# A change to a kernel

A Trainium2 kernel in raw Bass. Each change is traced through the code before it is run; then its result is given, and at the end why.

## The inputs

From the reference program:

~~~python
D_MODEL = 1024
BATCH = 1
SEQ = 512
DEPTH = 2
CHUNK = 64
D_HEAD = 64
QBLOCK = 128
ROPE_THETA = 10000.0
EPS = 1e-6
A_HEADS = 4
A_DV = 2 * D_HEAD
B_HEADS = 8
B_LOOKBACK = 8
B_BAND = (B_LOOKBACK + 1) * CHUNK
B_MAX_REL = 256
B_REL_SIZE = CHUNK + B_MAX_REL
C_HEADS = 4
C_DV = 2 * D_HEAD
N_BRANCH = 3
D_FF = 2816
A_QK = A_HEADS * 2 * D_HEAD
A_V = A_HEADS * A_DV
B_QKV = B_HEADS * D_HEAD
C_QK = C_HEADS * D_HEAD
C_V = C_HEADS * C_DV
SPLITS = (A_QK, A_QK, A_V, B_QKV, B_QKV, B_QKV, C_QK, C_QK, C_V, C_V, N_BRANCH * D_MODEL)
IN_COLS = sum(SPLITS)
DEPTH_2 = 1
ATT_HEADS = 8
ATT_HEAD_DIM = 64
ATT_WIDTH = ATT_HEADS * ATT_HEAD_DIM
ATT_PATTERNS = ((128, 1), (512, 4), (2048, 16))
ATT_BLOCK = 128
SSD_HEADS = 8
SSD_HEAD_DIM = 64
SSD_WIDTH = SSD_HEADS * SSD_HEAD_DIM
SSD_GROUPS = 2
SSD_STATE = 128
SSD_CHUNK = 128
SSD_CONV_CH = SSD_WIDTH + 2 * SSD_GROUPS * SSD_STATE
DT_MIN = 0.001
DT_MAX = 0.1
LRU_WIDTH = 512
LRU_BLOCKS = 8
LRU_C = 8.0
CONV_WIDTH = 4
def setup_inputs(seed=0):
    out = dict(first_inputs(seed))
    for name, value in second_inputs(seed + 1).items():
        if name != "x":
            out[name + "_2"] = value
    return out
def setup_inputs(seed=0):
    import zlib
    import numpy as np
    out = dict(_drawn_inputs(seed))
    spreads = {}
    factors = {'ffn1_norm': 3.103,
     'a_q_norm': 4.287,
     'a_k_norm': 4.213,
     'a_lambda_q1': 3.581,
     'a_subln': 9.904,
     'b_q_norm': 8.0,
     'b_k_norm': 8.0,
     'c_out_norm': 5.909,
     'ffn2_norm': 4.622,
     'ssd_conv_b_2': 17.988,
     'ssd_d_2': 37.432,
     'ssd_norm_2': 23.272,
     'lru_ba_2': 200.0,
     'lru_bx_2': 200.0,
     'a_lambda_q2': 3.668,
     'b_rel_bias': 2.902,
     'norm_mix_2': 5.355,
     'ssd_dt_bias_2': 4.889,
     'ssd_a_log_2': 5.742,
     'lru_conv_w_2': 26.016,
     'lru_conv_b_2': 64.0,
     'lru_wa_2': 64.0,
     'lru_wx_2': 41.296,
     'lru_lambda_2': 64.0,
     'norm_ffn_2': 8.0}
    for name, (base, spread) in spreads.items():
        noise = np.random.default_rng([zlib.crc32(name.encode()), seed]).standard_normal(out[name].shape)
        drawn = base * np.exp(spread * noise) if base else spread * noise
        out[name] = __import__('jax').numpy.asarray(drawn.astype(out[name].dtype))
    for name, factor in factors.items():
        out[name] = (out[name] * factor).astype(out[name].dtype)
    return out
~~~

## The kernel

This version passes the check below. Parts that the changes do not touch are left out, as marked.

~~~python
import math
from dataclasses import dataclass, field
import numpy as np
import concourse.bass as bass
from concourse import mybir
from concourse.alu_op_type import AluOpType as ALU
F32 = mybir.dt.float32
F32R = mybir.dt.float32r
ACT = mybir.ActivationFunctionType
P = 128
T = 512
D = 1024
KD = 8
KB = 1024
NEG = -1.0e30
# ... lines 16 to 29 left out
    at, out = 0, {}
# ... lines 31 to 40 left out
VEC, NVEC = vec_layout()
# ... lines 42 to 46 left out
class Steps:
    def __init__(self, nc, name, by=1):
        self.sem, self.by, self.n, self.at, self.counted = nc.alloc_semaphore(name), by, 0, {}, False
    def up(self, *keys):
        self.n += self.by
        for k in keys:
            if self.counted:
                assert self.at[k] == self.n, k
            else:
                assert k not in self.at, k
                self.at[k] = self.n
        return self.sem, self.by
    def sig(self, *keys):
        return self.sem, max(self.at[k] for k in keys) if self.counted else 0
    def total(self):
        return self.sem, max(self.at.values()) if self.counted else 0
# ... lines 63 to 65 left out
    def then_inc(self, sem, by):
        return self
    def wait_ge(self, sem, value):
        return self
# ... lines 70 to 76 left out
        self.engine, self.past = engine, {}
        self.dma_start = engine.dma_start
    def wait_ge(self, sem, value):
        if value > self.past.get(id(sem), 0):
            self.past[id(sem)] = value
            self.engine.wait_ge(sem, value)
# ... lines 83 to 161 left out
    def chunk(self, at, ticks, kt, n, loads, src, pre=(), post=(), gone=(), ext=False):
# ... lines 163 to 165 left out
        before = [self.mix(*x) for x in pre]
# ... lines 167 to 186 left out
    def fill(self, key, at, banks, chunks, need=None):
# ... lines 188 to 216 left out
        cs, at = [], self.now
# ... lines 218 to 221 left out
        banks = [2 * self.side, 2 * self.side + 1, 2 - 2 * self.side, 3 - 2 * self.side]
# ... lines 223 to 248 left out
def plan_ffn(p, st, keep):
    _, _, wd, l, _ = FFN[st]
    at = {}
# ... lines 252 to 258 left out
        at[0, name] = p.now
        p.fill((st, 0, name), p.now, banks, pieces(0, name, 8), need)
    def product(b, name, banks, need=None):
        at[b, name] = p.now
# ... lines 263 to 277 left out
    def down(g, last):
# ... lines 279 to 281 left out
        if last:
            steps = [(kb, m) for kb in range(2) for m in (0, 2, 4)] + [(0, 6), (1, 6)]
            home = {0: (4, 5), 2: (0, 1), 4: (2, 3), 6: (4, 5)}
        else:
            steps = [(kb, q + m) for q in (0, 4) for kb in range(2) for m in (0, 2)]
# ... lines 287 to 316 left out
    at["end"] = p.now
    return at
class Kernel:
    def __init__(self, nc, dram):
        self.nc, self.d = nc, dram
        self.bank = [nc.alloc_psum_tensor(f"bank{i}", [P, T], F32)[:, :] for i in range(8)]
        self.pe, self.act, self.dve = (Steps(nc, f"s_{n}_steps") for n in ("tensor", "scalar", "vector"))
# ... lines 324 to 330 stand in the diff
        for i in range(2):
            self.steps[f"table{i}"] = Steps(nc, f"s_table{i}_landed", 16)
            self.steps[f"swap{i}"] = Steps(nc, f"s_swap{i}_landed", 16)
        self.memory()
        self.layout()
    def sig(self, ref):
        return self.steps[ref[0]].sig(ref[1])
    def sb(self, name, cols, at, dt=F32):
        return self.nc.alloc_sbuf_tensor_at(f"k_{name}", [P, cols], dt, offset=at)[:, :]
    def memory(self):
# ... lines 341 to 349 left out
        hi, lo = sb("xh", 8 * T, xo, F32R), sb("xl", 8 * T, xo + 16 * KB, F32R)
        self.XN = [(tile(hi, i), tile(lo, i)) for i in range(8)]
        at = base + 48 * KB
# ... lines 353 to 357 left out
        self.C = C = sb("const", NCONST, at)
# ... lines 359 to 364 left out
        self.vec = sb("vec", NVEC, ph + 102 * KB)
        self.lamv = sb("lamv", 512, ph + 100 * KB)
# ... lines 367 to 398 left out
        self.XC, self.TAB2 = f("xc2", 4, 82), f("tab2", 2, 90)
# ... lines 400 to 406 stand in the diff
    def x_ready(self, st, k):
        if st == 0:
            return (f"x{k}", "x")
        before = st - 1
# ... lines 411 to 413 left out
        self.at = {}
        p.open_more(-9.0, None)
        for st in range(8):
# ... lines 417 to 424 left out
    def plan_mixer(self, p, st, l):
        at = {"start": p.now}
        out = lambda eng, job: (lambda m: (eng, ("out", st, job, m)))
        turns = lambda job: (lambda m: ("act" if m % 2 == 0 else "dve", ("out", st, job, m)))
        lin = lambda job, c0, n, eng: at.update({job: p.linear((st, job), "w_in", l, 0, KD, c0, n, out(eng, job))})
# ... lines 430 to 433 left out
        for job, c0 in (("bq", 1536), ("bk", 2048)):
# ... lines 435 to 455 left out
        at["end"] = p.now
        return at
    def plan_mixer2(self, p, st):
        at = {"start": p.now}
        turns = lambda job: (lambda m: ("act" if m % 2 == 0 else "dve", ("out", st, job, m)))
        def lin(job, c0, n, eng, name="w_in_2", r0=0, kts=KD):
            at[job] = p.linear((st, job), name, 0, r0, kts, c0, n, lambda m: (eng, ("out", st, job, m)))
        lin("q", 0, 512, "dve")
        lin("k", 512, 512, "act")
        lin("dt", 3072, 128, "dve")
        at["v"] = p.tokens((st, "v"), "w_in_2", 0, 1024, turns("v"))
# ... lines 467 to 479 stand in the diff
    def three(self, e, o, x, c, wh, wl, moving, first, end, ahead, marks):
        xh, xl, kx = x
        a, b = ((wh, wl), (xh, xl)) if moving else ((xh, xl), (wh, wl))
        e.wait_ge(*self.act.sig(("wh", c.i), ("xh",) + kx))
        e.matmul(o, a[0], b[0], start=first, stop=False, skip_group_check=True)
        e.wait_ge(*self.dve.sig(("xl",) + kx))
        if len(ahead) > 1:
            e.wait_ge(*self.sig(ahead[1]))
        if moving:
            e.matmul(o, wh, xl, start=False, stop=False, skip_group_check=True)
# ... lines 490 to 502 left out
    def pe_linear(self, e, groups, x, key):
        t, tile_ = groups[0].at, 0
        for g in groups:
            nt, k0, kts = len(g.banks), 0, sum(c.kt for c in g.chunks)
            for c in g.chunks:
                wh, wl = self.parts(c)
                for m in range(nt):
                    cols = slice(m * P, (m + 1) * P)
                    for k in range(c.kt):
                        yield t
                        t += 1
                        end, last = k0 + k == kts - 1, k == c.kt - 1
# ... lines 515 to 520 left out
    def pe_tokens(self, e, g, x, key):
        t, k0 = g.at, 0
        for c in g.chunks:
            wh, wl = self.parts(c)
            for m in range(4):
                s = slice(m * P, (m + 1) * P)
                for k in range(2):
                    yield t
                    t += 1
                    end = k0 + k == KD - 1
                    xh, xl, kx = x(k0 + k)
# ... lines 532 to 558 left out
    def pe_plain(self, e, st, name, row):
        g = self.p.group[st, 0, name]
        t, w = g.at, BLOCKS[0][1]
        for h, c in enumerate(g.chunks):
            wh, wl = self.parts(c)
            for m in range(4):
                for jj in range(2):
# ... lines 566 to 568 left out
                    end = row == "2" and j == 3
# ... lines 570 to 573 left out
    def pe_down(self, e, st, part, last):
        nf = BLOCKS[2 * part][1] // P
        steps = [(kb, m) for kb in range(2) for m in (0, 2, 4)] + [(0, 6), (1, 6)]
        if not last:
            steps = [(kb, q + m) for q in (0, 4) for kb in range(2) for m in (0, 2)]
        for kb, m0 in steps:
# ... lines 580 to 583 left out
            for m in range(2):
                cols = slice(m * P, (m + 1) * P)
                for k in range(nf):
                    yield t
                    t += 1
                    end, spent = kb == 1 and k == nf - 1, m == 1 and k == nf - 1
# ... lines 590 to 593 left out
    def pe_ffn(self, e, st):
# ... lines 595 to 599 left out
        for b in range(1, NB):
# ... lines 601 to 609 left out
            yield from self.pe_block(e, st, b, "P3", "S4", False)
        yield from self.pe_down(e, st, NB // 2 - 1, True)
    def pe_main(self, e):
        un = lambda st: (lambda k: self.UN[k] + ((st, "u", k),))
        xn = lambda st: (lambda k: self.XN[k] + ((st, "n", k),))
        for st in range(8):
# ... lines 616 to 618 left out
            elif st == 6:
                yield from self.pe_linear(e, at["q"], un(st), (st, "q"))
# ... lines 621 to 627 stand in the diff
                    yield from self.pe_linear(e, at["wo", g], y, (st, "wo", g))
            else:
# ... lines 630 to 649 left out
    def sp_main(self, e):
# ... lines 651 to 653 left out
        for n, (uid, count, free, source) in enumerate(self.p.transfers):
            for k in ahead.get(n, ()):
                e.dma_start(X3[:, k:k + 1, :], x[:, k:k + 1, :]).then_inc(*self.steps[f"x{k}"].up("x"))
# ... lines 657 to 661 left out
            e.dma_start(dst, src).then_inc(*self.steps[f"raw{uid}"].up(count))
        out = self.d["out"].rearrange("(k p) n -> p k n", p=P)
        for k in range(KD):
            e.wait_ge(*self.dve.sig(("y", k)))
            e.dma_start(out[:, k, :], self.X[k]).then_inc(*self.steps["out"].up(k))
        e.wait_ge(*self.steps["out"].here())
# ... lines 668 to 709 left out
        if st not in FFN:
# ... lines 711 to 715 left out
    def act_entry(self, e, st, k):
        s = self.SC[6 + k % 2]
        e.wait_ge(*self.sig(self.x_ready(st, k)))
        if st == 0:
            e.wait_ge(*self.steps["vec"].total())
# ... lines 721 to 772 left out
    def act_ffn_sums(self, e, st, q):
# ... lines 774 to 779 left out
        for name, src, key in (("S3", s, "ss"), ("S2", s, "s2"), ("S1", self.SC[9], "sq_"), ("S4", s, "s4")):
# ... lines 781 to 787 left out
            for i, j in enumerate(two):
                e.activation(self.SX[name][j][0], half(src, i), ACT.Copy).then_inc(*self.act.up(("xh", st, name, j)))
    def dve_ffn_sums(self, e, st, q):
        t = self.ffn_sums_ticks(st, q)
        s, d, qs, two = self.SC[6 + q], self.SC[8], self.SC[9], (2 * q, 2 * q + 1)
        def rests(name, src):
            for i, j in enumerate(two):
                hi, lo = self.SX[name][j]
                e.wait_ge(*self.act.sig(("xh", st, name, j)))
                e.tensor_tensor(lo, half(src, i), hi.bitcast(F32), ALU.subtract).then_inc(*self.dve.up(("xl", st, name, j)))
# ... lines 798 to 805 left out
        for i, j in enumerate(two):
            e.wait_ge(*self.dve.sig(("xl", st, "S3", j)))
# ... lines 808 to 813 left out
        if q:
            e.wait_ge(*self.dve.sig(("xl", st, "S1", 1)))
# ... lines 816 to 821 left out
        for i, j in enumerate(two):
            e.wait_ge(*self.dve.sig(("xl", st, "S1", two[1])))
# ... lines 824 to 840 left out
    def dve_plain(self, e, st):
        for t in range(4):
            yield self.at[st][0, "B22"] + 10.3 + 2 * t
            g = self.p.group[st, 0, "B22"]
            e.wait_ge(*self.pe.sig(("done", st, 0, "B22", t)))
# ... lines 846 to 849 left out
    def turned(self, b):
        if b == 0:
            return [(self.SC[t], ("up", t)) for t in range(4)]
# ... lines 853 to 859 stand in the diff
    def pe_turns(self, e, st, b):
        for q in range(BLOCKS[b][1] // P):
# ... lines 862 to 869 left out
            elif q > 1:
                e.wait_ge(*self.dve.sig(("xl", st, "h") + self.h_key(b, q - 2)))
            elif b:
                nf = BLOCKS[b - 1][1] // P
                back = nf - 2 + q if nf % 2 == 0 else nf - 1 - q
                e.wait_ge(*self.dve.sig(("xl", st, "h") + self.h_key(b - 1, back)))
# ... lines 876 to 879 left out
    def act_turns(self, e, st, b):
        for q in range(BLOCKS[b][1] // P):
# ... lines 882 to 887 left out
            e.activation(self.H[i][0], self.bank[6 + q % 2], ACT.Copy).then_inc(*self.act.up(("xh", st, "h", part, i)))
    def dve_turns(self, e, st, b):
        for q in range(BLOCKS[b][1] // P):
# ... lines 891 to 893 left out
            e.wait_ge(*self.act.sig(("xh", st, "h", part, i)))
            e.tensor_tensor(lo, self.bank[6 + q % 2], hi.bitcast(F32), ALU.subtract).then_inc(*self.dve.up(("xl", st, "h", part, i)))
# ... lines 896 to 898 left out
        w, banks = BLOCKS[b][1], self.p.group[st, b, "P1"].banks
# ... lines 900 to 1017 left out
                e.tensor_tensor(lo, self.SC[7 + (k - 1) % 2], hi.bitcast(F32), ALU.subtract).then_inc(*self.dve.up(("xl", st, "n", k - 1)))
    def qk_tiles(self, st):
        l, at, out = st // 3, self.at[st], []
        sg = 8 * l
        gains = {"aq": self.sm2[:, sg:sg + 1], "ak": self.vc(f"ak_{l}"), "bq": self.sm2[:, sg + 1:sg + 2], "bk": self.vc(f"bk_{l}")}
        for job in ("aq", "ak", "bq", "bk"):
# ... lines 1024 to 1035 left out
        for job, m, i, t, home, bank, gain, sums, s, r, mm_ in self.qk_tiles(st):
# ... lines 1037 to 1048 left out
        for job, m, i, t, home, bank, gain, sums, s, r, mm_ in self.qk_tiles(st):
# ... lines 1050 to 1072 left out
        for job, m, i, t, home, bank, gain, sums, s, r, mm_ in self.qk_tiles(st):
# ... lines 1074 to 1089 left out
        for job in ("cq", "ck"):
# ... lines 1091 to 1094 left out
    def pool_rotate(self, e, st):
        for n, (job, m, i, t, home, s) in enumerate(self.rotations(st)):
# ... lines 1097 to 1105 left out
            for r in range(0, P, 32):
                e.dma_start(s[r:r + 32, :], home[r ^ 32:(r ^ 32) + 32, :]).then_inc(*self.steps[f"swap{i % 2}"].up(("swap", st, job, m, r)))
    def dve_rotate(self, e, st, job, m, i, home, s):
        e.wait_ge(*self.steps[f"swap{i % 2}"].sig(("swap", st, job, m, 96)))
        e.wait_ge(*self.steps["const"].total())
# ... lines 1111 to 1115 left out
        for job, m, i, t, home, s in self.rotations(st):
# ... lines 1117 to 1133 left out
    def attention(self, st, kind):
        at = self.at[st]
        if kind == "a":
            start, end = at["start"] + 82.0, at["phase2"] - 18.0
            ring = lambda i: self.SC[(i // 2) % 4] if i % 2 == 0 else self.SC[4 + (i // 2) % 3]
            q = [(self.QKA[t], self.QKA[4 + t], self.LA[t], self.LA[4 + t]) + self.QKH[t % 2] for t in range(4)]
            ready = [(("dve", ("rot", st, "aq", t)), ("dve", ("rot", st, "ak", t))) for t in range(4)]
            v = lambda h, kt: self.QKA[8 + kt][:, h * P:(h + 1) * P]
            return dict(start=start, step=(end - start) / 37.0, ring=ring, q=q, ready=ready, v=v, dv=P, vjob="av", heads=1,
                        tab=lambda h: (self.TAB[1], ("table1", (st, "mask"))))
        ring = lambda i: self.SC[2 * ((i // 2) % 3) + i % 2]
        if kind == "b":
            start, end = at["phase2"] + 3.0, at["phase3"] - 1.0
            q = [(self.QKB[t], self.QKB[4 + t], self.LB[t], self.LB[4 + t]) + self.QKH[t % 2] for t in range(4)]
            ready = [(("dve", ("qn", st, "bq", t)), ("dve", ("qn", st, "bk", t))) for t in range(4)]
# ... lines 1149 to 1155 stand in the diff
        return dict(start=start, step=(end - start) / 37.0, ring=ring, q=q, ready=ready, v=v, dv=64, vjob="v", heads=2,
                    tab=lambda h: (self.TAB2[h % 2], (f"table{h % 2}", (st, "alibi", h))))
# ... lines 1158 to 1164 stand in the diff
                e.wait_ge(*self.pe.sig(("score", st, kind, 8 * t - 10)))
            elif kind == "b":
                e.wait_ge(*self.pe.sig(("score", st, "a", 30)))
            e.activation(qh, q, ACT.Copy).then_inc(*self.act.up(("qh", st, kind, t)))
            e.activation(kh, k, ACT.Copy).then_inc(*self.act.up(("kh", st, kind, t)))
# ... lines 1170 to 1176 stand in the diff
    def scores(self, e, outs, q, k, qcols, kcols, marks):
        qh, ql = q
        kh, kl = k
        for n, (x, y) in enumerate(((qh, kh), (ql, kh), (qh, kl))):
# ... lines 1181 to 1184 left out
    def pe_attention(self, e, st, kind):
        a = self.attention(st, kind)
# ... lines 1187 to 1326 left out
            e.tensor_tensor(y[t][1], self.bank[7], y[t][0].bitcast(F32), ALU.subtract).then_inc(*self.dve.up(("xl", st, "y", i, t), ("pair", st, kind, t)))
# ... lines 1328 to 1377 left out
        e.tensor_tensor(y[1], r, y[0].bitcast(F32), ALU.subtract).then_inc(*self.dve.up(("xl", st, "y", i, m)))
# ... lines 1379 to 1405 left out
        at = (0, 4 * P, 7 * P, 9 * P)
# ... lines 1407 to 1438 left out
        at = (0, 4 * P, 7 * P, 9 * P)
# ... lines 1440 to 1479 left out
                        e.tensor_tensor(self.MLO[k], dst, self.MHI[k].bitcast(F32), ALU.subtract).then_inc(*self.dve.up(("xl", st, "merged", k)))
# ... lines 1481 to 1488 left out
        for job in ("cq", "ck"):
# ... lines 1490 to 1521 left out
    def pool_tables(self, e, st):
        yield self.at[st]["start"] + 64.5
        e.wait_ge(*self.pe.sig(("done", st, "ak", 3)))
        e.dma_start(self.TAB[1], self.d["maskA"]).then_inc(*self.steps["table1"].up((st, "mask")))
        a = self.attention(st, "b")
        for h in range(8):
# ... lines 1528 to 1533 left out
            e.dma_start(self.TAB[s], self.d["relT"][st // 3, h]).then_inc(*self.steps[f"table{s}"].up((st, "rel", h)))
        r = self.retention_ticks(st)
        for h in range(4):
# ... lines 1537 to 1539 left out
            e.dma_start(self.TAB[s], self.d["decay"][h]).then_inc(*self.steps[f"table{s}"].up((st, "decay", h)))
    def m2_drains(self, st, job, n=1):
        at = self.at[st][job]
# ... lines 1543 to 1562 left out
    def dve_m2_xc(self, e, st):
        for j in range(2):
            for m, t, bank in self.m2_drains(st, ("xc", j)):
                yield t + 0.4
                e.wait_ge(*self.pe.sig(("done", st, ("xc", j), m)))
                self.conv_taps(e, bank, self.XC[2 * j + m], "lcw", "lcb", 2 * j + m, 4, [("out", st, ("xc", j), m)])
    def act_m2_gelu(self, e, st):
        for j in range(2):
            for m, t, bank in self.m2_drains(st, ("gelu", j)):
                yield self.at[st]["gelu", j][0].at + 16.4 + 0.1 * m
                e.wait_ge(*self.pe.sig(("done", st, ("gelu", j), m)))
                self.table(e, "gelu", False)
                e.activation(self.GE[2 * j + m], bank, ACT.Gelu_apprx_tanh).then_inc(*self.act.up(("out", st, ("gelu", j), m)))
# ... lines 1576 to 1587 left out
    def dve_m2_xbc(self, e, st):
        for m, t, bank in self.m2_drains(st, "xbc"):
            yield t + 0.4
            e.wait_ge(*self.pe.sig(("done", st, "xbc", m)))
            self.conv_taps(e, bank, self.CV[m], "cw", "cb", m, 8, [("out", st, "xbc", m)])
    def act_m2_xbc(self, e, st):
        for m, t, bank in self.m2_drains(st, "xbc"):
            yield t + 4.5
            e.wait_ge(*self.dve.sig(("out", st, "xbc", m)))
# ... lines 1597 to 1605 stand in the diff
            yield t + 5.0 * i
            e.wait_ge(*self.dve.sig(("out", st, ("xc", q), 1)))
            e.wait_ge(*self.steps["wb"].total())
# ... lines 1609 to 1615 stand in the diff
    def lru_tiles(self, m):
        i = m % 2
        return self.SC[6 + 2 * i], self.SC[7 + 2 * i], (self.AV[2 * m] if m < 2 else (self.ACC, self.R)[i])
    def act_lru(self, e, st, q):
        t, banks = self.lru_ticks(st, q), self.lru_banks(st, q)
        two = (2 * q, 2 * q + 1)
        sp, nsp = self.sm3[:, 296:300], self.sm3[:, 300:304]
        for i, m in enumerate(two):
# ... lines 1624 to 1626 left out
            if q:
                e.wait_ge(*self.dve.sig(("xl", st, "y", 1, m - 2)))
# ... lines 1629 to 1649 left out
        for m in two:
            r, g, a = self.lru_tiles(m)
            yield t + 20.0 + 3 * (m % 2)
            e.wait_ge(*self.dve.sig(("lru", st, m)))
            y = self.Y2[self.y2(1, m)]
            if m == 3:
                e.wait_ge(*self.pe.sig(("score", st, "m2", 30)))
            e.activation(y[0], r, ACT.Copy).then_inc(*self.act.up(("xh", st, "y", 1, m)))
    def dve_lru(self, e, st, q):
# ... lines 1659 to 1673 left out
        for m in two:
# ... lines 1675 to 1681 left out
            e.wait_ge(*self.act.sig(("out", st, ("gelu", m // 2), m % 2)))
            e.tensor_tensor(r, r, self.GE[m], ALU.mult).then_inc(*self.dve.up(("lru", st, m)))
            yield t + 21.0 + 3 * (m % 2)
            y = self.Y2[self.y2(1, m)]
            e.wait_ge(*self.act.sig(("xh", st, "y", 1, m)))
            e.tensor_tensor(y[1], r, y[0].bitcast(F32), ALU.subtract).then_inc(*self.dve.up(("xl", st, "y", 1, m)))
# ... lines 1688 to 1730 left out
    def dve_steps(self, e, st):
# ... lines 1732 to 1742 left out
        e.tensor_tensor(b3(s["dt"]), b3(b[:, 0:32]), bc8(self.vec[:, c:c + 8]), ALU.add).then_inc(*self.dve.up(("dtb", st)))
# ... lines 1744 to 1757 left out
    def act_steps(self, e, st):
# ... lines 1759 to 1763 left out
        e.activation(self.sm3[:, 256:264], self.vec[:, c:c + 8], ACT.Exp).then_inc(*self.act.up(("av", st)))
        yield t + 27.0
        e.wait_ge(*self.dve.sig(("decraw", st)))
        if self.loaded not in ("natural_log_exp_and_others", "exp_and_others"):
            self.table(e, "exp_and_others")
        e.activation(s["dec"], s["dec"], ACT.Exp).then_inc(*self.act.up(("dec", st)))
        e.activation(self.sm3[:, 264:296], s["tot"], ACT.Exp).then_inc(*self.act.up(("cdec", st)))
    def ssd_ticks(self, st):
        x = self.at[st]["xbc"]
        t = done_tick(x[1], 1)
        u = done_tick(x[3], 1)
# ... lines 1775 to 1782 stand in the diff
    def pe_ssd_setup(self, e, st):
        t = self.ssd_ticks(st)
        for c in range(4):
            yield t["xdt", c]
            b = self.bank[4 + c]
            e.wait_ge(*self.act.sig(("ct", st, 3)))
            e.wait_ge(*self.sig((("dve", ("max", st, "m2", 30)), ("dve", ("max", st, "m2", 31)), ("act", ("pt", st, "m2", 31)),
                                 ("dve", ("pair", st, "m2", 3)))[c]))
# ... lines 1791 to 1793 left out
        for g in range(2):
            yield t["bc", g]
            e.wait_ge(*self.act.sig(("ct", st, 6 + g)))
            e.wait_ge(*self.dve.sig(("xdt", st, 2 * g + 1)))
# ... lines 1798 to 1804 left out
    def pe_ssd_state(self, e, st):
        t = self.ssd_ticks(st)
        for c in range(3):
            yield t["state", c]
            e.wait_ge(*self.dve.sig(("xdc", st, c)))
# ... lines 1810 to 1824 left out
    def dve_ssd_setup(self, e, st):
        t, s = self.ssd_ticks(st), self.ssd_steps()
        r3 = lambda a: a.rearrange("p (h n) -> p h n", h=8)
        for c in range(4):
            yield t["xdt", c] + 0.8
            e.wait_ge(*self.pe.sig(("xT", st, c)))
            e.wait_ge(*self.dve.sig(("dt", st)))
            e.tensor_tensor(r3(self.XDT[c]), r3(self.bank[4 + c]), self.spread(s["dt"], c), ALU.mult).then_inc(*self.dve.up(("xdt", st, c)))
        for c in range(3):
            yield t["state", c] - 1.0
            e.wait_ge(*self.act.sig(("dec", st)))
# ... lines 1836 to 1843 stand in the diff
            if c == 0:
                e.tensor_copy(self.PRV[0], self.bank[7]).then_inc(*self.dve.up(("prev", st, 0)))
# ... lines 1846 to 1848 left out
            e.tensor_tensor(r3(self.PRV[c]), r3(self.PRV[c - 1]), self.spread(self.sm3[:, 264:296], c), ALU.mult).then_inc(*self.dve.up())
            e.wait_ge(*self.dve.here())
            e.tensor_tensor(self.PRV[c], self.PRV[c], self.bank[7], ALU.add).then_inc(*self.dve.up(("prev", st, c)))
# ... lines 1852 to 1854 left out
    def pe_ssd_heads(self, e, st):
        t, s = self.ssd_ticks(st), self.ssd_steps()
        for q in range(4):
            for j in range(2):
                h = 2 * q + j
                yield t["head", q] + 0.5 * j
# ... lines 1861 to 1867 left out
                    i = e.matmul(b[:, c * P:(c + 1) * P], col, self.tri, start=True, stop=True, skip_group_check=True)
                i.then_inc(*self.pe.up(("seg", st, h)))
# ... lines 1870 to 1876 stand in the diff
                e.wait_ge(*self.dve.sig(("lc", st, h)))
                e.wait_ge(*self.dve.sig(("prev", st, 2)))
                for c in range(4):
                    x = slice(c * P, (c + 1) * P)
                    i = e.matmul(o[base:base + 64, x], self.XDT[c][:, h * 64:(h + 1) * 64], L[:, x], start=c == 0, stop=c == 0, skip_group_check=True)
                    if c:
                        i = e.matmul(o[base:base + 64, x], self.PRV[c - 1][:, h * 64:(h + 1) * 64], C[:, x], start=False, stop=True,
                                     skip_group_check=True)
                i.then_inc(*self.pe.up(("y", st, h)))
    def act_ssd_heads(self, e, st):
        t = self.ssd_ticks(st)
        for q in range(4):
            for j in range(2):
# ... lines 1890 to 1892 left out
                e.wait_ge(*self.pe.sig(("seg", st, h)))
# ... lines 1894 to 1902 left out
    def dve_ssd_heads(self, e, st):
        t, s = self.ssd_ticks(st), self.ssd_steps()
        for q in range(4):
            for j in range(2):
# ... lines 1907 to 1910 left out
                e.wait_ge(*self.steps["seg"].total())
                e.wait_ge(*self.dve.sig(("ncs", st)))
                for c in range(4):
                    x = slice(c * P, (c + 1) * P)
                    i = e.scalar_tensor_tensor(out=L[:, x], in0=self.bank[4 + j][:, x], scalar=s["ncs"][:, c * 8 + h:c * 8 + h + 1],
                                               in1=self.SEG[:, x], op0=ALU.add, op1=ALU.add)
                    i.then_inc(*self.dve.up(*([("lmask", st, h)] if c == 3 else [])))
            for j in range(2):
                h = 2 * q + j
                L, C = self.ssd_tiles(h)
                yield t["head", q] + 4.2 + 0.8 * j
                e.wait_ge(*self.act.sig(("ct", st, 6 + h // 4)))
# ... lines 1923 to 1929 stand in the diff
            e.wait_ge(*self.dve.here())
            e.scalar_tensor_tensor(out=x, in0=x, scalar=0.5, in1=self.Z2[q], op0=ALU.mult, op1=ALU.mult).then_inc(*self.dve.up(("yg", st, q)))
    def pe_ssd_norm(self, e, st, g):
        yield self.ssd_ticks(st)["norm", g]
# ... lines 1934 to 1936 left out
    def act_ssd_norm(self, e, st, g):
        t = self.ssd_ticks(st)["norm", g]
        for j in range(2):
# ... lines 1940 to 1948 stand in the diff
        self.table(e, "natural_log_exp_and_others")
        self.act_rstd(e, self.R, self.bank[7], 1.0 / 256, 1, ("srstd", st, g))
        for j in range(2):
            m = 2 * g + j
            yield t + 4.0 + j
            e.wait_ge(*self.dve.sig(("sn", st, m)))
# ... lines 1955 to 1957 left out
            e.activation(y[0], self.CV[m], ACT.Copy).then_inc(*self.act.up(("xh", st, "y", 2, m)))
    def dve_ssd_norm(self, e, st, g):
# ... lines 1960 to 1967 left out
        for j in range(2):
            m = 2 * g + j
            e.scalar_tensor_tensor(out=self.CV[m], in0=self.CV[m], scalar=self.vc("sn", m), in1=self.R, op0=ALU.mult,
                                   op1=ALU.mult).then_inc(*self.dve.up(("sn", st, m)))
        for j in range(2):
# ... lines 1973 to 1975 left out
            e.wait_ge(*self.act.sig(("xh", st, "y", 2, m)))
            e.tensor_tensor(y[1], self.CV[m], y[0].bitcast(F32), ALU.subtract).then_inc(*self.dve.up(("xl", st, "y", 2, m)))
    def dve_m2_out(self, e, st):
        for part in range(3):
            for m in range(KD):
                g = self.at[st]["wo", part][m // 2]
                yield done_tick(g, m % 2) + 0.4
                before = ("dve", ("x", st, part - 1, m)) if part else self.x_ready(st, m)
                self.dve_residual(e, st, part, m, 1.0, ("done", st, "wo", part, m), g.banks[m % 2], before)
# ... lines 1985 to 1987 left out
    def act_m2_out(self, e, st):
        for m in range(KD):
# ... lines 1990 to 2012 stand in the diff
        e.memset(self.WB, 0.0).then_inc(*self.dve.up(("wbzero", st)))
    def table(self, e, name, put=True):
# ... lines 2015 to 2023 left out
    def act_start(self, e):
        yield -20.0
        e.dma_start(self.vec, self.d["vpack"]).then_inc(*self.steps["vec"].up("vec"))
# ... lines 2027 to 2029 left out
    def dve_start(self, e):
# ... lines 2031 to 2034 left out
        for k in range(KD):
            yield -8.8 + 2.0 * (k // 2) + 0.1 * k
            if k == 0:
                e.wait_ge(*self.steps["vec"].total())
                e.wait_ge(*self.pe.sig(("warm", 3)))
            self.dve_entry(e, 0, k)
    def pool_start(self, e):
# ... lines 2042 to 2048 stand in the diff
        self.act_softplus(e, self.sm3[:, 296:300], self.sm3[:, 300:304], ("lamexp",))
# ... lines 2050 to 2053 left out
    def dve_params(self, e):
        c = lambda i: self.sm2[:, i:i + 1]
        yield 4.2
        e.wait_ge(*self.steps["vec"].total())
        for i, n in enumerate(("n1_0", "n2_0", "n1_1", "n2_1", "nf2")):
            c0 = VEC[n][0] + 4
            e.tensor_scalar(self.neg[:, 4 * i:4 * i + 4], self.vec[:, c0:c0 + 4], -1.0, None, ALU.mult).then_inc(*self.dve.up())
        lam = VEC["lam"][0]
        e.tensor_scalar(self.sm3[:, 296:300], self.vec[:, lam:lam + 4], -1.0, None, ALU.mult).then_inc(*self.dve.up(("lamneg",)))
# ... lines 2063 to 2067 left out
            e.tensor_scalar(c(o + 2), self.vc(f"sub_{l}"), 1.0 - lam_init, None, ALU.mult).then_inc(*self.dve.up())
        for l in range(2):
# ... lines 2070 to 2076 stand in the diff
                                   c(o + 5)).then_inc(*self.dve.up(("lamdot", l)))
        yield 24.0
# ... lines 2079 to 2112 left out
        for st in FFN:
            s += [self.pe_ffn_norm(e, st)] + [self.pe_turns(e, st, b) for b in range(NB)]
        for st in (1, 4, 6):
            s.append(self.pe_mixer_norm(e, st))
        for st in (1, 4):
            s += [self.pe_qk(e, st), self.pe_attention(e, st, "a"), self.pe_attention(e, st, "b"), self.pe_heads(e, st, "a"),
                  self.pe_retention(e, st), self.pe_heads(e, st, "c")]
        s += [self.pe_attention(e, 6, "m2"), self.pe_steps(e, 6), self.pe_lru(e, 6, 0), self.pe_lru(e, 6, 1), self.pe_ssd_setup(e, 6),
              self.pe_ssd_state(e, 6), self.pe_ssd_heads(e, 6), self.pe_ssd_norm(e, 6, 0), self.pe_ssd_norm(e, 6, 1)]
# ... lines 2122 to 2126 left out
        for st in FFN:
            s += [self.act_ffn_norm(e, st), self.act_ffn_sums(e, st, 0), self.act_ffn_sums(e, st, 1), self.act_plain(e, st),
                  self.act_blocks(e, st), self.act_downs(e, st)] + [self.act_turns(e, st, b) for b in range(NB)]
        for st in (1, 4):
# ... lines 2131 to 2136 left out
              self.act_attention(e, 6, "m2"), self.act_pairs(e, 6, "m2", 0), self.act_steps(e, 6), self.act_m2_gelu(e, 6),
# ... lines 2138 to 2142 left out
        for st in FFN:
            s += [self.dve_ffn_norm(e, st), self.dve_ffn_sums(e, st, 0), self.dve_ffn_sums(e, st, 1), self.dve_plain(e, st),
                  self.dve_blocks(e, st), self.dve_downs(e, st)] + [self.dve_turns(e, st, b) for b in range(NB)]
        for st in (1, 4):
# ... lines 2147 to 2152 left out
              self.dve_halves(e, 6, "m2"), self.dve_attention(e, 6, "m2"), self.dve_pairs(e, 6, "m2", 0), self.dve_steps(e, 6),
# ... lines 2154 to 2159 left out
        for st in (1, 4):
# ... lines 2161 to 2187 left out
def constants():
# ... lines 2189 to 2208 left out
    alibi = np.stack([np.where(ok, -s * r + np.log(np.maximum(cnt, 1)), NEG) for s in slopes]).astype(f)
    seg = np.tile(np.where(np.arange(P)[None, :] >= p, 0.0, NEG), (1, 4)).astype(f)
# ... lines 2211 to 2214 left out
def host_arrays(inp):
# ... lines 2216 to 2246 left out
    lam = np.concatenate([a[f"a_lambda_{n}"][l] for l in range(2) for n in ("q1", "k1", "q2", "k2")])
# ... lines 2248 to 2264 left out
~~~

## The check

Each version is built for the chip and then run in the instruction-level simulator with its race detector on. The run must end, and the outputs must be finite and agree with the reference within bounds. A version can fail by a data race, a semaphore race, a deadlock, NaN or inf, wrong values, a read of memory that it has not written, or a refusal by the build. The simulator fills memory that was never written with NaN and refuses most reads of bytes that still belong to an earlier tile.

## Change 1, to the kernel above

~~~diff
--- before.py
+++ after.py
@@ -324,7 +324,7 @@
         self.steps = {"pe": self.pe, "act": self.act, "dve": self.dve}
         for i in range(RAW + XRAW):
             self.steps[f"raw{i}"] = Steps(nc, f"s_raw{i}_landed", 16)
-        for n in ("vec", "const", "wb", "seg", "out"):
+        for n in ("vec", "const", "lam", "wb", "seg", "out"):
             self.steps[n] = Steps(nc, f"s_{n}_landed", 16)
         for i in range(KD):
             self.steps[f"x{i}"] = Steps(nc, f"s_x{i}_landed", 16)
@@ -400,7 +400,7 @@
         self.WB = sb("wbd", 8 * P, ph + 94 * KB)
         self.QKH2 = [tuple(f("qkh2", 2, 98, F32R)), tuple(f("qki2", 2, 44, F32R))]
         self.CV, self.XDT, self.BTK, self.CBT = f("cv2", 8, 48), f("xdt", 4, 64), f("btk", 2, 72), f("cbt", 2, 76)
-        self.PRV, self.XDC, self.SEG = f("prv", 3, 80), f("xdc", 1, 86)[0], f("seg", 1, 88)[0]
+        self.PRV, self.XDC, self.SEG = f("prv", 3, 80), f("xdc", 1, 90)[0], f("seg", 1, 92)[0]
     def vc(self, n, i=0):
         c = VEC[n][0] + i
         return self.vec[:, c:c + 1]
@@ -467,13 +467,13 @@
         for j in range(2):
             lin(("gelu", j), 3080 + 256 * j, 256, "act")
             lin(("xc", j), 3592 + 256 * j, 256, "dve")
+        lin("xbc", 2048, 1024, "dve")
         lin("z", 1536, 512, "dve")
-        lin("xbc", 2048, 1024, "dve")
         for g, r0 in enumerate((0, 1024, 512)):
             if g == 2:
                 p.open_more(p.now, ("pe", ("spent", len(p.chunks) - 1)))
             at["wo", g] = p.linear((st, "wo", g), "w_out_2", 0, r0, 4, 0, D, lambda m, g=g: ("dve", ("x", st, g, m)))
-        at["z"][1].need, at["xbc"][1].need = [("act", ("i", st, 1))], [("act", ("i", st, 3))]
+        at["xbc"][1].need, at["wo", 0][0].need = [("act", ("i", st, 1))], [("act", ("i", st, 3))]
         p.drained[4], p.drained[5] = (("dve", ("lmask", st, h)) for h in (6, 7))
         at["end"] = p.now
         return at
@@ -621,7 +621,7 @@
                 yield from self.pe_linear(e, at["k"], xn(st), (st, "k"))
                 yield from self.pe_linear(e, at["dt"], xn(st), (st, "dt"))
                 yield from self.pe_tokens(e, at["v"], xn(st), (st, "v"))
-                for job in (("gelu", 0), ("xc", 0), ("gelu", 1), ("xc", 1), "z", "xbc"):
+                for job in (("gelu", 0), ("xc", 0), ("gelu", 1), ("xc", 1), "xbc", "z"):
                     yield from self.pe_linear(e, at[job], xn(st), (st, job))
                 for g in range(3):
                     y = lambda k, g=g: self.Y2[self.y2(g, k)] + ((st, "y", g, k),)
@@ -853,7 +853,7 @@
         _, u, v, _, _ = self.ffn_tiles(b)
         return [(u[0], ("h", b, 0)), (u[1], ("h", b, 1)), (v[0], ("h", b, 2)), (v[1], ("h", b, 3))]
     def turn_tick(self, st, b, q):
-        return (self.at[st][0, "B22"] + 20.0 if b == 0 else self.at[st][b, "P3"] + 12.0) + 1.6 * q
+        return (self.at[st][0, "B22"] + 30.0 if b == 0 else self.at[st][b, "P3"] + 12.0) + 1.6 * q
     def h_key(self, b, q):
         nf = BLOCKS[b][1] // P
         return b // 2, (b % 2) * nf + q
@@ -1149,7 +1149,7 @@
             v = lambda h, kt: self.QKB[8 + kt][:, h * 64:(h + 1) * 64]
             return dict(start=start, step=(end - start) / 37.0, ring=ring, q=q, ready=ready, v=v, dv=64, vjob="bv", heads=2,
                         tab=lambda h: (self.TAB[h % 2], (f"table{h % 2}", (st, "rel", h))))
-        start, end = at["start"] + 56.0, at["z"][1].at + 12.0
+        start, end = at["start"] + 56.0, at["xbc"][1].at + 8.0
         q = [(self.QK2[t], self.QK2[4 + t], self.L2[t], self.L2[4 + t]) + self.QKH2[t % 2] for t in range(4)]
         ready = [(("dve", ("out", st, "q", t)), ("act", ("out", st, "k", t))) for t in range(4)]
         v = lambda h, kt: self.QK2[8 + kt][:, h * 64:(h + 1) * 64]
@@ -1158,7 +1158,7 @@
     def act_halves(self, e, st, kind):
         a = self.attention(st, kind)
         for t, (q, k, ql, kl, qh, kh) in enumerate(a["q"]):
-            yield a["start"] + (8 * t - 2.5) * a["step"]
+            yield a["start"] + (8 * t - 8.0 if t else -2.5) * a["step"]
             for ref in a["ready"][t]:
                 e.wait_ge(*self.sig(ref))
             if t > 1:
@@ -1170,7 +1170,7 @@
     def dve_halves(self, e, st, kind):
         a = self.attention(st, kind)
         for t, (q, k, ql, kl, qh, kh) in enumerate(a["q"]):
-            yield a["start"] + (8 * t - 2.0) * a["step"]
+            yield a["start"] + (8 * t - 7.5 if t else -2.0) * a["step"]
             e.wait_ge(*self.act.sig(("kh", st, kind, t)))
             e.tensor_tensor(ql, q, qh.bitcast(F32), ALU.subtract).then_inc(*self.dve.up())
             e.tensor_tensor(kl, k, kh.bitcast(F32), ALU.subtract).then_inc(*self.dve.up(("kl", st, kind, t)))
@@ -1597,9 +1597,9 @@
             self.table(e, "silu", False)
             e.activation(self.CV[m], self.CV[m], ACT.Silu).then_inc(*self.act.up(("ct", st, m)))
     def lru_ticks(self, st, q):
-        return self.at[st]["z"][q].at + (2.0 if q == 0 else 18.0)
+        return (self.at[st]["xbc"][0].at if q == 0 else self.at[st]["z"][1].at) + 2.0
     def lru_banks(self, st, q):
-        return self.at[st]["xc", 1][0].banks if q == 0 else self.at[st]["z"][1].banks
+        return self.at[st]["xc", 1][0].banks if q == 0 else self.at[st]["z"][0].banks
     def pe_lru(self, e, st, q):
         t, banks = self.lru_ticks(st, q), self.lru_banks(st, q)
         for i, m in enumerate((2 * q, 2 * q + 1)):
@@ -1609,7 +1609,7 @@
             if i:
                 e.wait_ge(*self.act.sig(("i", st, m - 1)))
             else:
-                e.wait_ge(*self.dve.sig(("out", st, ("xc", 1), 1) if q == 0 else ("out", st, "z", 3)))
+                e.wait_ge(*self.dve.sig(("out", st, ("xc", 1), 1) if q == 0 else ("out", st, "z", 1)))
             e.matmul(self.bank[banks[0]], self.WB[:, m * P:(m + 1) * P], self.XC[m], start=True, stop=True, skip_group_check=True)
             e.matmul(self.bank[banks[1]], self.WB[:, (4 + m) * P:(5 + m) * P], self.XC[m], start=True, stop=True,
                      skip_group_check=True).then_inc(*self.pe.up(("ri", st, m)))
@@ -1775,8 +1775,8 @@
         out = {("xdt", c): t + 8.0 + 3 * c for c in range(4)}
         out.update({("bc", g): u + 6.0 + 1.5 * g for g in range(2)})
         out.update({("state", c): u + 10.0 + 4.5 * c for c in range(3)})
-        out.update({("head", q): u + 14.6 + 7.5 * q for q in range(4)})
-        out.update({("norm", g): out["head", 2 * g + 1] + 13.0 for g in range(2)})
+        out.update({("head", q): u + 38.6 + 7.5 * q for q in range(4)})
+        out.update({("norm", g): out["head", 2 * g + 1] + 16.0 for g in range(2)})
         return out
     def spread(self, a, c):
         return a[:, c * 8:c * 8 + 8].rearrange("p (h o) -> p h o", o=1).broadcast_to([P, 8, 64])
@@ -1836,8 +1836,7 @@
             if c:
                 e.wait_ge(*self.pe.sig(("state", st, c - 1)))
             else:
-                e.wait_ge(*self.act.sig(("xh", st, "y", 1, 3)))
-                e.wait_ge(*self.dve.sig(("xl", st, "y", 1, 3), ("xdt", st, 3)))
+                e.wait_ge(*self.dve.sig(("xl", st, "y", 1, 1), ("xdt", st, 3)))
             e.tensor_tensor(r3(self.XDC), r3(self.XDT[c]), self.spread(s["dec"], c), ALU.mult).then_inc(*self.dve.up(("xdc", st, c)))
             yield t["state", c] + 1.5
             e.wait_ge(*self.pe.sig(("state", st, c)))
@@ -1870,7 +1869,7 @@
             for j in range(2):
                 h = 2 * q + j
                 L, C = self.ssd_tiles(h)
-                yield t["head", q] + 6.5 + 0.8 * j
+                yield t["head", q] + 9.0 + 0.8 * j
                 o, base = self.bank[6], 64 * j
                 if j == 0:
                     e.wait_ge(*self.dve.sig(("skip", st, q - 1)) if q else self.act.sig(("btk", st, 1)))
@@ -1923,7 +1922,7 @@
                 e.tensor_tensor(C, C, self.CV[6 + h // 4], ALU.mult).then_inc(*self.dve.up())
                 e.wait_ge(*self.act.sig(("lexp", st, h), ("cbt", st, h // 4)))
                 e.tensor_tensor(L, L, self.CBT[h // 4], ALU.mult).then_inc(*self.dve.up(("lc", st, h)))
-            yield t["head", q] + 9.0
+            yield t["head", q] + 12.0
             e.wait_ge(*self.pe.sig(("y", st, 2 * q + 1)))
             x = self.CV[q]
             e.scalar_tensor_tensor(out=x, in0=x, scalar=self.vc("dsk", q), in1=self.bank[6], op0=ALU.mult, op1=ALU.add).then_inc(*self.dve.up(("skip", st, q)))
@@ -1940,9 +1939,7 @@
             m = 2 * g + j
             yield t - 7.5 * (1 - j) - 3.0
             e.wait_ge(*self.dve.sig(("yg", st, m)))
-            e.wait_ge(*self.dve.sig(("rs", 6, "sn", 0) if g else ("lru", st, 3)))
-            if g == 0 and j == 0:
-                e.wait_ge(*self.act.sig(("xh", st, "y", 1, 3)))
+            e.wait_ge(*self.dve.sig(("rs", 6, "sn", 0) if g else ("xl", st, "y", 1, 3)))
             e.activation(self.SC[8 + j], self.CV[m], ACT.Square).then_inc(*self.act.up(("ysqr", st, m)))
         yield t + 1.0
         e.wait_ge(*self.pe.sig(("ysum", st, g)))
@@ -1990,23 +1987,27 @@
             yield done_tick(self.at[st]["wo", 2][m // 2], m % 2) + 0.9
             self.act_entry(e, st + 1, m)
     def pool_m2(self, e, st):
-        yield self.at[st]["start"] + 33.0
+        a = self.attention(st, "m2")
+        for h in range(8):
+            t, s = h // 2, h % 2
+            yield self.at[st]["start"] + 34.0 if t == 0 else a["start"] + (8 * t - 0.4) * a["step"]
+            if t:
+                e.wait_ge(*self.dve.sig(("max", st, "m2", 8 * t - 2 + s)))
+            else:
+                e.wait_ge(*self.dve.sig(("wbzero", st)))
+            e.dma_start(self.TAB2[s], self.d["alibi"][h]).then_inc(*self.steps[f"table{s}"].up((st, "alibi", h)))
+            if h == 1:
+                self.pool_gates(e, st)
+        yield a["start"] + 34.0 * a["step"]
+        e.wait_ge(*self.dve.sig(("max", st, "m2", 31)))
+        e.dma_start(self.SEG, self.d["segmask"]).then_inc(*self.steps["seg"].up("seg"))
+    def pool_gates(self, e, st):
         e.wait_ge(*self.dve.sig(("wbzero", st)))
         for i, n in enumerate(("lru_wa_2", "lru_wx_2")):
             for m in range(4):
                 for j in range(2):
                     o = (i * 4 + m) * P + j * 64
                     e.dma_start(self.WB[j * 64:j * 64 + 64, o:o + 64], self.d[n][0, 2 * m + j]).then_inc(*self.steps["wb"].up((i, m, j)))
-        a = self.attention(st, "m2")
-        for h in range(8):
-            t, s = h // 2, h % 2
-            yield self.at[st]["start"] + 34.0 if t == 0 else a["start"] + (8 * t - 0.4) * a["step"]
-            if t:
-                e.wait_ge(*self.dve.sig(("max", st, "m2", 8 * t - 2 + s)))
-            e.dma_start(self.TAB2[s], self.d["alibi"][h]).then_inc(*self.steps[f"table{s}"].up((st, "alibi", h)))
-        yield self.lru_ticks(st, 1) + 25.0
-        e.wait_ge(*self.dve.sig(("xl", st, "y", 1, 3)))
-        e.dma_start(self.SEG, self.d["segmask"]).then_inc(*self.steps["seg"].up("seg"))
     def dve_wb(self, e, st):
         yield self.at[st]["start"] + 10.0
         e.wait_ge(*self.dve.sig(("r", st)))
@@ -2042,7 +2043,7 @@
         yield -20.0
         e.wait_ge(*self.steps["x7"].sig("x"))
         e.dma_start(self.C, self.d["cpack"]).then_inc(*self.steps["const"].up("const"))
-        e.dma_start(self.lamv, self.d["lampack"]).then_inc(*self.steps["const"].up("lam"))
+        e.dma_start(self.lamv, self.d["lampack"]).then_inc(*self.steps["lam"].up("lam"))
     def act_params(self, e):
         yield 21.8
         e.wait_ge(*self.dve.sig(("lamneg",)))
@@ -2070,7 +2071,7 @@
             o = 8 * l
             yield 20.0 + 0.1 * l
             s, lv = self.SC[5], self.lamv[:, l * 256:(l + 1) * 256]
-            e.wait_ge(*self.steps["const"].total())
+            e.wait_ge(*self.steps["lam"].total())
             e.wait_ge(*self.dve.here())
             e.tensor_tensor_reduce(s[:, 0:64], lv[:, 0:64], lv[:, 64:128], 1.0, 0.0, ALU.mult, ALU.add, c(o + 4)).then_inc(*self.dve.up())
             e.tensor_tensor_reduce(s[:, 64:128], lv[:, 128:192], lv[:, 192:256], 1.0, 0.0, ALU.mult, ALU.add,
~~~

### Trace

1. Hunks in order.
- `steps`: new DMA semaphore "lam".
- Layout: `XDC` moves from 86 to 90 and `SEG` from 88 to 92 (KiB in the phase area).
- `plan_mixer2`: xbc is planned before z; `need` moves from z[1]/xbc[1] to xbc[1]/wo0[0].
- `pe_main`: the same swap.
- `turn_tick`: block 0 goes from +20 to +30.
- m2 attention end becomes `xbc[1].at + 8`.
- `act_halves`/`dve_halves`: earlier ticks for t > 0, for kinds a, b and m2.
- `lru_ticks`, `lru_banks`, `pe_lru`: second half moves to z[1].at + 2, on z[0]'s banks.
- `ssd_ticks`: head and norm later.
- `dve_ssd_setup`: the c == 0 wait now names lru tile 1.
- Head product +9, skip +12.
- `act_ssd_norm`: waits merged.
- `pool_m2`: tables first, gates in a helper, SEG after attention.
- `lampack` DMA and its reader use "lam".

2. "lam". Before, both DMAs incremented "const" and `total()` was 32; now each has one DMA, so both totals are 16. The reader of `lamv` is printed: `e.wait_ge(*self.steps["lam"].total())` precedes `tensor_tensor_reduce`. Does a const reader lose its wait? `dve_rotate` has its own `self.steps["const"].total()`. Other const readers lie mostly in left-out lines. Splitting also gives each DMA its own count, which the Trainium skill's DMA page recommends. The printed accesses close.

3. Memory of XDC and SEG. One [128, 512] float32 tile is 2 KiB per partition. `TAB2` occupies 90–94, `XC` 82–90, `PRV` 80–86, and `WB` starts at 94. So XDC takes TAB2[0] and SEG takes TAB2[1]; neither touches XC any more, and no space is added.

4. Is TAB2[1] free when SEG lands? Table reuse waits `("max", st, "m2", 8 * t - 2 + s)`: for t = 1 this is 6 and 7, for t = 3 it is 22 and 23. The last uses by that rule are 30 for slot 0 and 31 for slot 1. SEG waits for `("max", st, "m2", 31)`, which is on the one DVE counter and so covers both. The last alibi DMA on slot 1 was awaited by its consumer before max 31. Closed.

5. Is TAB2[0] free when XDC is written? The write waits `("xdt", st, 3)`. That multiply waits `("xT", st, 3)`, whose PE instruction waits `("dve", ("pair", st, "m2", 3))`, the last attention pair. By step 4's reuse rule the table has been read then. Closed.

6. PRV against XC. PRV[1] and PRV[2] cover 82–86, which are XC[0] and XC[1]; lru tiles 0 and 1 read those. The new wait `("xl", st, "y", 1, 1)` follows both tiles. XC[2] and XC[3] (86–90) stay live until lru tile 3, and nothing of PRV, XDC or SEG now lies there. Dropping the tile-3 wait is therefore consistent with the move.

7. Tick estimate, taking two-tile groups at 16 ticks from `lru_banks` and the tile loops: q, k, dt and v end near 104; gelu/xc end at 168; xbc groups start at 168, 184, 200, 216; z groups at 232 and 248; wo0 at 264. These numbers rest on left-out planner lines, so they serve for order only.

8. Banks. The pairs alternate: xc1 on B, xbc0 A, xbc1 B, xbc2 A, xbc3 B, z0 A, z1 B, wo0[0] A. First lru half: pair B at xbc0.at + 2, after `("out", st, ("xc", 1), 1)`; the next user xbc[1] has need `("i", st, 1)`. Second half: z[0]'s pair A at z[1].at + 2, after `("out", st, "z", 1)`; the next A user is wo0[0], with need `("i", st, 3)`. z[1] works in B meanwhile. The distance from lru start to the held group is 14 ticks in both halves, as before. No same-bank pair stays unordered.

9. Attention end. With end = 192 and start = 56, step = 136/37 ≈ 3.7. The last scores are issued near 56 + 30 × 3.7 = 167. CV[0] is written near 184, after `("done", st, "xbc", 0)`, which PE issues after those scores; matmuls complete in order by the Trainium skill's TensorE page. Could CV lie over attention tiles still being read? The homes of QK2 and L2 are left out, but the score reads precede it. Not settled for every tile.

10. Halves. For m2, t = 1 runs at tick 56 and needs k tile 1, finished by about 48. For t = 2 the tick is 8 steps in and the wait is score 6, already issued; for t = 3 it is 16 steps in and the wait is score 14. For b, t = 1 runs at phase2 + 3 and waits a's score 30, while a ends at phase2 − 18. Could DVE halves block DVE's own rotation for a, t = 1? The rotation ticks are left out; the halves now come at start + 82, after ak's product. No cycle follows from the printed lines.

11. Heads. Start u + 38.6 ≈ 270.6. PE seg comes at 270.6; lc at +4.2 and +5.0; y at +9 and +9.8; skip at +12. The y of q + 1 waits skip q, issued 4.5 ticks after head q + 1 begins, while that y is at +9: no inversion. Does DVE's lmask of q + 1 now run before skip q, and so before `("y", ...)` of q? Yes. That is safe if the L tiles last four heads, since skip q − 2 falls at head q − 3. `ssd_tiles` is left out, so this remains a risk rather than a finding.

12. lru half 1 runs to about 274 and overlaps head 0. lru tiles are SC[6..9], ACC and R. The norm squares write SC[8 + j] after `("xl", st, "y", 1, 3)`; that DVE subtract itself waits `("xh", st, "y", 1, 3)`, so the removed ACT wait is implied. R is written afterwards too. Whether L or C reach SC[6] or SC[7] in q = 0 is left out.

13. Norm ticks: group 0, j = 0 falls at head1 + 16 − 10.5 = head0 + 13, after yg 0 at head0 + 12; j = 1 falls at head1 + 13, after head1 + 12. ACT does not get ahead of DVE. Group 1 keeps the same offsets.

14. `pool_m2`: h = 0 and h = 1 wait `wbzero`; after h = 1 the sixteen gate DMAs raise "wb" to 256, and `pe_lru` waits `total()`. `pool_gates` holds no `yield`, so the plain call runs at once. Each gate block writes a WB region zeroed before it. Closed.

15. `turn_tick` only delays block 0's turns on PE, ACT and DVE together, with their waits kept. Block 1's turns stand at P3 + 12, after its own products, so the order of turns should remain.

16. Weighing: the riskiest new access is SEG and XDC over the table slots, closed by `("max", st, "m2", 31)` and by the xdt 3 chain to pair 3. Remaining doubt sits in the head tiles and the homes of QK2 and L2, which are not printed. The bank, need and wait changes agree with one another, so a pass is forecast.

Verdict before the run: it passes the check (chance of passing: 70 in 100).

### Result

The version passed the check.

## Why change 1 passed

A near version failed with a data race:

~~~text
RaceCondition: Single-core race (core 0)
READ(k_lc_99) without proper synchronization with prior op WRITE(k_tab2_109) that updates s_table1_landed to 240, but this READ only waited on s_table1_landed >= 208. The prior op is SDMA packets on SWDGE queue 0 (qPoolDynamic) engines 0,1,2,3,4,5,6,7,8,9,10,11,12,13,14,15 (#125 on engine 0).
Prior Instruction I-1388 :  PL DMACopy out=[dt.float32@k_tab2_109_set+512:[[1024, 128], [1, 512]]] in=[dt.float32@in_alibi_set+65536:[[512, 128], [1, 512]]] queue=qPoolDynamic mode=Copy oob_is_err=True cce_op=AluOpType.bypass single_packet=False ant_dge_precooked=False  update:S[s_table1_landed]+=16
[cut]
~~~

From that version to this one:

~~~diff
--- before.py
+++ after.py
@@ -1776,5 +1776,5 @@
         out.update({("bc", g): u + 6.0 + 1.5 * g for g in range(2)})
         out.update({("state", c): u + 10.0 + 4.5 * c for c in range(3)})
-        out.update({("head", q): u + 14.6 + 7.5 * q for q in range(4)})
+        out.update({("head", q): u + 38.6 + 7.5 * q for q in range(4)})
         out.update({("norm", g): out["head", 2 * g + 1] + 16.0 for g in range(2)})
         return out
@@ -1994,4 +1994,6 @@
             if t:
                 e.wait_ge(*self.dve.sig(("max", st, "m2", 8 * t - 2 + s)))
+            else:
+                e.wait_ge(*self.dve.sig(("wbzero", st)))
             e.dma_start(self.TAB2[s], self.d["alibi"][h]).then_inc(*self.steps[f"table{s}"].up((st, "alibi", h)))
             if h == 1:
~~~

The most breakable place is the reordering in `pool_m2`. Formerly it opened with the `wbzero` wait before the gate DMAs, so the alibi loads came after it. Now the h = 0 and h = 1 loads come first, and `else: e.wait_ge(*self.dve.sig(("wbzero", st)))` restores that order.

The near version lacks this `else`. Its message names a DMA into `k_tab2_109` from `in_alibi_set+65536`, which is 1 × 128 × 512, so h = 1. Unwaited, that write raced a READ of `k_lc_99`, whose reader had only waited for `s_table1_landed >= 208`. Likely two stages of seven slot-1 loads give 224, and this load makes 240; 208 is then the sixth slot-1 load of stage 4, which would put the reader in that stage's retention. `k_lc_99`'s definition and the reader's engine are not printed.

A DMA write over a tile's bytes must be ordered after the earlier reads. A yield tick orders nothing between engines. `dve_wb` waits for `("r", st)` before its work, and Pool then waits on DVE's counter. The passing run shows that this chain covers the old read. The other differing line, the head tick, does not touch the named pair.

The trace in hindsight. Step 14 comes nearest: it records that h = 0 and h = 1 wait `wbzero`, but it uses this only for WB's zeroing and never asks which earlier tile still owns the TAB2 bytes. Step 16 names SEG and XDC over the table slots as riskiest; the near run raced on slot 1's first alibi load (h = 1) instead. Steps 4 to 6 close those later reuses soundly. Steps 9, 10, 11, 12 and 15 lean on left-out lines; the pass settles in the simulator the homes of QK2 and L2 under CV, the half ticks and the head tiles. Timing on a chip is not run.

To carry over. When a DMA is moved ahead of a wait that stood before it, ask which earlier tile shares its destination bytes, and check that some wait still follows that tile's last read, even if the wait is named for another buffer.
